# A change to a kernel

A Trainium2 kernel in Tile. Each change is traced through the code before it is run; then its result is given, and at the end why.

## The inputs

From the reference program:

~~~python
D_MODEL = 1024
BATCH = 1
SEQ = 1024
DEPTH = 2
CHUNK = 64
LEFT_CHUNKS = 8
BAND_CHUNKS = LEFT_CHUNKS + 1
BAND = BAND_CHUNKS * CHUNK
HEAD_DIM = 64
MIX_WIDTH = D_MODEL
RWKV_WIDTH = MIX_WIDTH // 2
ATT_WIDTH = MIX_WIDTH - RWKV_WIDTH
RWKV_HEADS = RWKV_WIDTH // HEAD_DIM
ATT_HEADS = ATT_WIDTH // HEAD_DIM
DECAY_LORA = 64
AAA_LORA = 64
GATE_LORA = 128
RWKV_COLS = 3 * RWKV_WIDTH + DECAY_LORA + AAA_LORA + GATE_LORA
IN_COLS = RWKV_COLS + 3 * ATT_WIDTH
MAX_REL = 2 * CHUNK
CONV_WIDTH = 31
D_FF = 4 * D_MODEL
NORM_EPS = 1e-6
LN_EPS = 1e-5
GN_EPS = 64e-5
kernel_name = "rwkv7_chunkattn_conformer_hybrid"
_drawn_inputs = setup_inputs
def setup_inputs(seed: int = 0) -> dict:
    key = jax.random.key(seed)
    ks = jax.random.split(key, 40)
    nrm = lambda i, shape, scale: jax.random.normal(ks[i], shape, jnp.float32) * scale
    gain = lambda i, n: 1.0 + 0.05 * jax.random.normal(ks[i], (n,), jnp.float32)
    return {
        "x": nrm(0, (BATCH, SEQ, D_MODEL), 1.0),
        "l0_norm_mix": gain(1, D_MODEL),
        "l0_w_in": nrm(2, (D_MODEL, IN_COLS), D_MODEL ** -0.5),
        "l0_shift_mu": jax.random.uniform(ks[3], (RWKV_COLS,), jnp.float32),
        "l0_w0": jax.random.uniform(ks[4], (RWKV_WIDTH,), jnp.float32, -6.0, 1.0),
        "l0_w2": nrm(5, (DECAY_LORA, RWKV_WIDTH), DECAY_LORA ** -0.5),
        "l0_a0": nrm(6, (RWKV_WIDTH,), 0.1),
        "l0_a2": nrm(7, (AAA_LORA, RWKV_WIDTH), AAA_LORA ** -0.5),
        "l0_g2": nrm(8, (GATE_LORA, RWKV_WIDTH), GATE_LORA ** -0.5),
        "l0_k_k": 0.85 + nrm(9, (RWKV_WIDTH,), 0.05),
        "l0_k_a": 1.0 + nrm(10, (RWKV_WIDTH,), 0.05),
        "l0_r_k": nrm(11, (RWKV_WIDTH,), 0.1),
        "l0_lnx_w": gain(12, RWKV_WIDTH),
        "l0_lnx_b": nrm(13, (RWKV_WIDTH,), 0.02),
        "l0_rel_bias": nrm(14, (ATT_HEADS, 2 * MAX_REL + 1), 0.5),
        "l0_w_out": nrm(15, (MIX_WIDTH, D_MODEL), MIX_WIDTH ** -0.5),
        "l0_norm_ffn": gain(16, D_MODEL),
        "l0_ffn_up": nrm(17, (D_MODEL, D_FF), D_MODEL ** -0.5),
        "l0_ffn_down": nrm(18, (D_FF, D_MODEL), D_FF ** -0.5),
        "l1_norm_mix": gain(19, D_MODEL),
        "l1_pw1": nrm(20, (D_MODEL, 2 * D_MODEL), D_MODEL ** -0.5),
        "l1_pw1_b": nrm(21, (2 * D_MODEL,), 0.02),
        "l1_dw": nrm(22, (CONV_WIDTH, D_MODEL), CONV_WIDTH ** -0.5),
        "l1_dw_b": nrm(23, (D_MODEL,), 0.02),
        "l1_ln_w": gain(24, D_MODEL),
        "l1_ln_b": nrm(25, (D_MODEL,), 0.02),
        "l1_pw2": nrm(26, (D_MODEL, D_MODEL), D_MODEL ** -0.5),
        "l1_pw2_b": nrm(27, (D_MODEL,), 0.02),
        "l1_norm_ffn": gain(28, D_MODEL),
        "l1_ffn_up": nrm(29, (D_MODEL, D_FF), D_MODEL ** -0.5),
        "l1_ffn_down": nrm(30, (D_FF, D_MODEL), D_FF ** -0.5),
        "final_norm": gain(31, D_MODEL),
    }
def setup_inputs(seed=0):
    import zlib
    import numpy as np
    out = dict(_drawn_inputs(seed))
    spreads = {}
    factors = {'l0_a0': 3.435,
     'l0_k_k': 2.949,
     'l0_lnx_w': 2.683,
     'l0_lnx_b': 6.647,
     'l1_norm_mix': 8.028,
     'l1_pw1_b': 18.493,
     'l1_dw_b': 15.161,
     'l1_ln_b': 7.519,
     'l1_pw2_b': 5.18,
     'l1_ln_w': 3.009}
    for name, (base, spread) in spreads.items():
        noise = np.random.default_rng([zlib.crc32(name.encode()), seed]).standard_normal(out[name].shape)
        drawn = base * np.exp(spread * noise) if base else spread * noise
        out[name] = __import__('jax').numpy.asarray(drawn.astype(out[name].dtype))
    for name, factor in factors.items():
        out[name] = (out[name] * factor).astype(out[name].dtype)
    return out
~~~

## The kernel

This version passes the check below. Parts that the changes do not touch are left out, as marked.

~~~python
import math
from contextlib import ExitStack, contextmanager, nullcontext
import concourse.bass as bass
import concourse.tile as tile
from concourse import mybir
from concourse._compat import with_exitstack
F32 = mybir.dt.float32
F32R = mybir.dt.float32r
AF = mybir.ActivationFunctionType
ALU = mybir.AluOpType
AX = mybir.AxisListType
P = 128
D = 1024
SEQ = 1024
T = 512
KT = 8
KH = 4
C = 64
RT = 256
NCH = RT // C
RW = 512
DFF = 4096
TAPS = 31
EXTW = 767
KEYS = 640
RING = 768
RWKV_TILES = 14
Q0, K0, V0 = 14, 18, 22
VECS = [
# ... lines 30 to 33 left out
VOFF = {}
# ... lines 35 to 38 left out
NVEC = _o
CONSTS = [("ident", 128), ("bones", 128), ("mask", 128), ("xinit", 128), ("scan1", NCH * (C + 1))]
COFF = {}
# ... lines 42 to 45 left out
NCONST = _o
LINE = 32
RUN = 6, 12, 6
def whole(n):
    return -(-n // LINE) * LINE
@with_exitstack
def encoder_trunk(ctx: ExitStack, tc: tile.TileContext, x, vecs, consts, ext, w2a2, g2, w_in, w_out,
                  up0, dn0, pw1, pw2, up1, dn1, out):
    nc = tc.nc
    PS = bass.MemoryType.PSUM
    cpool = ctx.enter_context(tc.tile_pool(name="cpool", bufs=1))
    xpool = ctx.enter_context(tc.tile_pool(name="xpool", bufs=8))
    spool = ctx.enter_context(tc.tile_pool(name="spool", bufs=8))
    wpool = ctx.enter_context(tc.tile_pool(name="wpool", bufs=2))
    dpool = ctx.enter_context(tc.tile_pool(name="dpool", bufs=2))
    tiny = ctx.enter_context(tc.tile_pool(name="tiny", bufs=1))
    dram = ctx.enter_context(tc.tile_pool(name="dram", bufs=1, space=bass.MemoryType.DRAM))
    ps = {}
    wide = [False]
    wb = [None]
    extra = [None]
    deferred = []
    def psum(tag):
        return ps[tag].tile([P, T], F32, tag=tag, name=tag)
    @contextmanager
    def banks(**counts):
        with ExitStack() as st:
            for tag, n in counts.items():
                ps[tag] = st.enter_context(tc.tile_pool(name="ps_" + tag, bufs=n, space=PS, reuse_waits="tile"))
            yield
    cst = cpool.tile([P, whole(NCONST)], F32, tag="cst", name="cst")
    nc.scalar.dma_start(cst[:, 0:P], consts[:, 0:P])
    nc.scalar.dma_start(cst[:, P:NCONST], consts[:, P:])
    vec = cpool.tile([P, whole(VOFF["dw"])], F32, tag="vec", name="vec")
    nc.scalar.dma_start(vec[:, 0 : VOFF["dw"]], vecs[:, 0 : VOFF["dw"]])
    def con(name, lo=0, n=None):
        n = dict(CONSTS)[name] if n is None else n
        return cst[:, COFF[name] + lo : COFF[name] + lo + n]
    def v(name, j):
        return vec[:, VOFF[name] + j : VOFF[name] + j + 1]
    ident, bones = con("ident"), con("bones")
    ones = cpool.tile([P, P], F32, tag="ones", name="ones")
    nc.gpsimd.memset(ones[:], 1.0)
    small = cpool.tile([P, LINE], F32, tag="small", name="small")
# ... lines 90 to 96 left out
    OMM = VOFF["dw"]
# ... lines 98 to 102 left out
    offd = cpool.tile([P, 4, 16], F32, tag="offd", name="offd")
# ... lines 104 to 107 left out
    cent = cpool.tile([P, C], F32, tag="cent", name="cent")
    nc.vector.tensor_tensor(out=cent[:], in0=ident[:, 0:C], in1=ident[:, C:P], op=ALU.add)
    nc.vector.tensor_scalar(cent[:], cent[:], -1.0 / C, None, op0=ALU.add)
    sfin = cpool.tile([P, 4, C], F32, tag="sfin", name="sfin")
    nc.gpsimd.memset(sfin[:], 0.0)
    pd = [dram.tile([P, SEQ], F32, tag=f"pd{i}", name=f"pd{i}") for i in range(Q0)]
    vd = dram.tile([SEQ, RW], F32, tag="vd", name="vd")
    ph = {i: dram.tile([P, SEQ], F32, tag=f"ph{i}", name=f"ph{i}") for i in range(Q0, V0)}
    pl = {i: dram.tile([P, SEQ], F32, tag=f"pl{i}", name=f"pl{i}") for i in range(Q0, V0)}
    yd = [dram.tile([P, SEQ], F32, tag=f"yd{i}", name=f"yd{i}") for i in range(KT)]
    xd = [[dram.tile([P, T], F32, tag=f"xd{h}_{i}", name=f"xd{h}_{i}") for i in range(KT)] for h in range(2)]
    level = {"run": 10, "support": 1_000_000, "mixer": 2_000_000, "attn": 3_000_000, "dense": 4_000_000}
    class At:
        def __init__(self, name):
            self.name = name
        def __enter__(self):
            self.save = tc.cur_priority
            tc.cur_priority = level[self.name]
        def __exit__(self, *a):
            level[self.name] = tc.cur_priority
            tc.cur_priority = self.save
    runs = {"n": 0, "size": 1, "head": None}
    def dense(*a, **k):
        lead = runs["n"] % runs["size"] == 0
        with At("dense" if lead else "run"):
            ins = nc.tensor.matmul(*a, **k)
        if lead:
            runs["head"] = ins
        else:
            tc.add_manual_dep(ins.ins, runs["head"].ins.name,
                              mybir.DependencyInfo(mybir.DependencyClass.NoSync, mybir.DependencyReason.DATA),
                              reason="dense steps in runs")
        runs["n"] += 1
    def run_of(n):
        runs.update(n=0, size=n)
    def boost():
        return At("support")
    def tmp(tag="t1"):
        return dpool.tile([P, T], F32, tag=tag, name=tag)
    def split(src, k, scale=None):
        pool = extra[0] if extra[0] is not None and k < 2 else spool
        hi = pool.tile([P, T], F32R, tag="xh", name="xh")
        lo = pool.tile([P, T], F32R, tag="xl", name="xl")
        if scale is None:
            nc.scalar.copy(hi[:], src)
            nc.vector.tensor_tensor(out=lo[:], in0=src, in1=hi[:].bitcast(F32), op=ALU.subtract)
        else:
            nc.scalar.activation(hi[:], src, AF.Copy, scale=scale)
            nc.vector.scalar_tensor_tensor(out=lo[:], in0=src, scalar=scale, in1=hi[:].bitcast(F32),
                                           op0=ALU.mult, op1=ALU.subtract)
        return hi, lo
    ALL = slice(0, T)
    class Stat:
        def __init__(self, pool=None, pre="", ps=None):
            self.acc, self.pool, self.pre, self.ps, self.r = None, pool or dpool, pre, ps or "d", None
        def add(self, src, cols=ALL):
            if self.acc is None:
                self.acc = self.pool.tile([P, T], F32, tag=self.pre + "acc", name="acc", bufs=1)
                nc.scalar.activation(self.acc[:], src, AF.Square)
            else:
                sq = self.pool.tile([P, T], F32, tag=self.pre + "t2", name="t2")
                nc.scalar.activation(sq[:, cols], src[:, cols], AF.Square)
                nc.vector.tensor_tensor(out=self.acc[:, cols], in0=self.acc[:, cols], in1=sq[:, cols], op=ALU.add)
        def sums(self, eps_col=0):
            q = psum("o" if wide[0] and self.ps == "d" else self.ps)
            with At("dense") if wide[0] else nullcontext():
                for j in range(4):
                    nc.tensor.matmul(q[:, j : j + 1], self.acc[:, j * P : (j + 1) * P], ones[:, 0:1], start=True, stop=True)
            c = tiny.tile([P, 4], F32, tag="rc", name="rc", bufs=4)
            nc.vector.tensor_scalar(c[:], q[:, 0:4], 1.0 / D, kc[:, eps_col : eps_col + 1], op0=ALU.mult, op1=ALU.add)
            nc.vector.reciprocal(out=c[:], in_=c[:])
            nc.scalar.activation(c[:], c[:], AF.Sqrt)
            self.part = q, c
        def spread(self):
            q, c = self.part
            with At("dense") if wide[0] else nullcontext():
                for j in range(4):
                    nc.tensor.transpose(q[:, j * P : (j + 1) * P], c[:, j : j + 1].to_broadcast([P, P]), ident)
            self.r = self.pool.tile([P, T], F32, tag=self.pre + "rstd", name="rstd", bufs=1)
            nc.scalar.copy(self.r[:], q[:])
        def rstd(self, eps_col=0):
            if self.r is None:
                self.sums(eps_col)
                self.spread()
            return self.r
    def weight_part(src, n):
        raw = wpool.tile([P, KH, P], F32, tag="wr", name="wr", bufs=4)
        nc.sync.dma_start(raw[:].rearrange("p a b -> p (a b)").rearrange("p (k n) -> p k n", n=n),
                          src.rearrange("(k p) n -> p k n", p=P))
        hi = wb[0].tile([P, KH, P], F32R, tag="wh", name="wh")
        lo = wb[0].tile([P, KH, P], F32R, tag="wl", name="wl")
        nc.scalar.copy(hi[:], raw[:])
        nc.vector.tensor_tensor(out=lo[:], in0=raw[:], in1=hi[:].bitcast(F32), op=ALU.subtract)
        return hi, lo
    def weights(w, row0, m):
        return [weight_part(w[row0 + k0 * P : row0 + (k0 + KH) * P, P * m : P * m + P], P) for k0 in range(0, KT, KH)]
    SPARE = ["d", "d", "a", "a"]
    def gemm(w, row0, mts, rhs, evac, st=None, first=(), taper=False, after=None, halves=False):
        mts = list(mts)
        step = 2 if wide[0] else 1
        units = [(mts[i : i + step], ALL) for i in range(0, len(mts), step)]
        late = st if wide[0] and st is not None and st.r is None else None
        if late is not None and len(units) > 2:
            units[2:3] = [([m], ALL) for m in units[2][0]]
        if taper:
            cuts = (slice(0, T // 2), slice(T // 2, T)) if halves else (ALL,)
            units[-1:] = [([m], c) for c in cuts for m in units[-1][0]]
        held, late_m, loaded = [], [], {}
        def tail():
            with boost():
                for m, c in late_m:
                    after(m, c)
            late_m.clear()
        def flush():
            with boost():
                for m, c, q in held:
                    evac(m, q, c)
            held.clear()
        def get(m):
            if m not in loaded:
                loaded[m] = weights(w, row0, m)
            return loaded[m]
        for i, (grp, cols) in enumerate(units):
            with boost():
                ws = [first[i]] if i < len(first) else [get(m) for m in grp]
            qs = [psum(SPARE[i] if first and i < len(SPARE) else "d") for _ in grp]
            for k in range(KT):
                if i == 1 and k == 6 and late is not None:
                    with boost():
                        late.spread()
                    flush()
                if k == KT // 2:
                    while deferred:
                        deferred.pop(0)()
                    if late_m:
                        tail()
                xh, xl = rhs[k]
                for q, parts in zip(qs, ws):
                    hi, lo = (a[:, k % KH, :] for a in parts[k // KH])
                    dense(q[:, cols], hi, xh[:, cols], start=(k == 0), stop=False)
                    dense(q[:, cols], hi, xl[:, cols], start=False, stop=False)
                    dense(q[:, cols], lo, xh[:, cols], start=False, stop=(k == KT - 1))
            held += [(m, cols, q) for m, q in zip(grp, qs)]
            if i == 0 and late is not None:
                with boost():
                    late.sums()
            else:
                flush()
            if after is not None:
                late_m += [(m, cols) for m in grp]
        if late_m:
            deferred.append(tail)
    IN_ORDER = [12, 13] + [t for j in range(4) for t in (j, 4 + j, 8 + j)] + list(range(14, 22))
    def load_x(h, xrp, out=None):
        raws = [xrp.tile([P, KT * P], F32, tag="xr", name="xr", bufs=4) for _ in range(4)]
        def fetch(lo, hi):
            for t in range(4):
                nc.sync.dma_start(raws[t][:, lo:hi], x[h * T + t * P : h * T + (t + 1) * P, lo:hi])
        first = []
        if h == 0:
            fetch(0, 2 * P)
            fetch(2 * P, T)
            first.append(weights(w_in, 0, IN_ORDER[0]))
            fetch(T, D)
            first.append(weights(w_in, 0, IN_ORDER[1]))
        else:
            fetch(0, D)
        xs, rhs = [], []
        st = Stat(pool=out, ps="c")
        for k in range(KT):
            q = psum("w" if k % 2 else "a") if h == 0 else psum("w")
            for t in range(4):
                nc.tensor.transpose(q[:, t * P : (t + 1) * P], raws[t][:, k * P : (k + 1) * P], ident)
            if h == 0:
                rhs.append(split(q[:], k, v("g0", k)))
                xt = xpool.tile([P, T], F32, tag="x", name="x")
                if k % 2:
                    nc.vector.tensor_copy(xt[:], q[:])
                else:
                    nc.scalar.copy(xt[:], q[:])
                xs.append(xt)
            else:
                xt = xrp.tile([P, T], F32, tag="xo", name="xo", bufs=2)
                nc.scalar.copy(xt[:], q[:])
                nc.sync.dma_start(xd[1][k][:], xt[:])
                st.add(xt[:])
        for xt in xs:
            st.add(xt[:])
        return xs, rhs, st, first
    def reload_x(h, lp):
        rhs = []
        with boost():
            for k in range(KT):
                xt = lp.tile([P, T], F32, tag="xo", name="xo", bufs=4)
                nc.sync.dma_start(xt[:], xd[h][k][:])
                rhs.append(split(xt[:], k, v("g0", k)))
        return rhs
    def w_in_gemm(h, rhs, st, first=()):
        def evac(m, q, cols):
            rstd = st.rstd()
            s = tmp("t1")
            if Q0 <= m < K0:
                nc.vector.scalar_tensor_tensor(out=s[:], in0=q[:], scalar=0.125, in1=rstd[:],
                                               op0=ALU.mult, op1=ALU.mult)
            else:
                nc.vector.tensor_tensor(out=s[:], in0=q[:], in1=rstd[:], op=ALU.mult)
            ts = slice(h * T, (h + 1) * T)
            if Q0 <= m < V0:
                hi = tmp("t2")
                nc.scalar.copy(hi[:].bitcast(F32R), s[:])
                nc.vector.tensor_tensor(out=s[:].bitcast(F32R), in0=s[:], in1=hi[:], op=ALU.subtract)
                nc.gpsimd.dma_start(ph[m][:, ts], hi[:])
                nc.gpsimd.dma_start(pl[m][:, ts], s[:])
            else:
                nc.gpsimd.dma_start(pd[m][:, ts], s[:])
        run_of(RUN[0])
        gemm(w_in, 0, IN_ORDER, rhs, evac, st, first)
        run_of(RUN[2])
        qs = [psum(tag) for tag in SPARE]
        for k in range(KT):
            with boost():
                hi, lo = (a[:].rearrange("p a b -> p (a b)")
                          for a in weight_part(w_in[k * P : (k + 1) * P, V0 * P : V0 * P + RW], RW))
            xh, xl = rhs[k]
            for t, q in enumerate(qs):
                ts = slice(t * P, (t + 1) * P)
                dense(q[:], xh[:, ts], hi, start=(k == 0), stop=False)
                dense(q[:], xl[:, ts], hi, start=False, stop=False)
                dense(q[:], xh[:, ts], lo, start=False, stop=(k == KT - 1))
        with boost():
            for t, q in enumerate(qs):
                s = tmp("t1")
                nc.scalar.activation(s[:], q[:], AF.Copy, scale=st.part[1][:, t : t + 1])
                nc.gpsimd.dma_start(vd[h * T + t * P : h * T + (t + 1) * P, :], s[:])
    def rwkv(h, rp, nbuf):
        keep = {}
        for n, w in (("xdt", C), ("wx", C + 1)):
            t = rp.tile([P, whole(NCH * w)], F32, tag=n, name=n)
            t = keep[n] = t[:, 0 : NCH * w].rearrange("p (c t) -> p c t", t=w)
            nc.gpsimd.memset(t, 0.0)
        for i in range(2):
            t = keep["xt", i] = rp.tile([P, NCH, 2, C], F32, tag=f"xt{i}", name=f"xt{i}")
            nc.gpsimd.memset(t[:], 0.0)
        units = []
        for tb in range(2 * h, 2 * h + 2):
            units += rwkv_block(tb, rp, nbuf, keep)
        n = len(units)
        for i in range(n + 2):
            gens = []
            if i >= 2:
                gens.append(units[i - 2][2]())
            if 1 <= i <= n:
                gens.append(units[i - 1][1]())
            if i < n:
                gens.append(units[i][0]())
            while gens:
                for g in list(gens):
                    try:
                        next(g)
                    except StopIteration:
                        gens.remove(g)
    def rwkv_block(tb, rp, nbuf, keep):
        t0 = tb * RT
        lora_in = {}
        def e(tag="e", bufs=6):
            return rp.tile([P, RT], F32, tag=tag, name=tag, bufs=bufs)
        def load_p(ct):
            t = rp.tile([P, whole(RT + 1)], F32, tag="pt", name="pt", bufs=2)
            if tb == 0:
                nc.gpsimd.memset(t[:, 0:1], 0.0)
                nc.sync.dma_start(t[:, 1 : RT + 1], pd[ct][:, 0:RT])
            else:
                nc.sync.dma_start(t[:, 0 : RT + 1], pd[ct][:, t0 - 1 : t0 + RT])
            return t
        def mix(ct, dst):
            t = load_p(ct)
            d = e()
            nc.scalar.activation(d[:], t[:, 1 : RT + 1], AF.Copy, scale=vec[:, OMM + ct : OMM + ct + 1])
            nc.vector.scalar_tensor_tensor(out=dst, in0=t[:, 0:RT], scalar=v("mu", ct), in1=d[:],
                                           op0=ALU.mult, op1=ALU.add)
        def bank():
            return psum("w")
        def rbank():
            return bank()[:, 0:RT]
        def vbank():
            return psum("v")[:, 0:RT]
        def cbank():
            return psum("c")
        def head_sums(q, src):
            for b in range(RT // P):
                nc.tensor.matmul(q[:, 2 * b : 2 * b + 2], src[:, b * P : (b + 1) * P], bones[:, 0 : C + 1 : C],
                                 start=True, stop=True)
            return tiny.tile([P, 4], F32, tag="hs", name="hs", bufs=3)
        def head_spread(q, r, wide):
            nc.scalar.copy(wide[:].rearrange("p (h c) -> p h c", c=C), r[:].unsqueeze(2).to_broadcast([P, 4, C]))
            for b in range(RT // P):
                nc.tensor.transpose(q[:, b * P : (b + 1) * P], wide[:, b * P : (b + 1) * P], ident)
        def shared():
            xwa = e()
            mix(12, xwa[:])
            nc.scalar.activation(xwa[0:64, :], xwa[0:64, :], AF.Tanh)
            sg = rp.tile([P, RT], F32, tag="sg", name="sg", bufs=2)
            mix(13, sg[:])
            nc.scalar.activation(sg[:], sg[:], AF.Tanh, scale=0.5)
            nc.vector.tensor_scalar(sg[:], sg[:], 0.5, 0.5, op0=ALU.mult, op1=ALU.add)
            lora_in["sg"] = sg
            for i, s in enumerate((slice(0, C), slice(C, P))):
                o = slice(C - C * i, P - C * i)
                st = lora_in[i] = rp.tile([P, RT], F32R, tag=f"xl{i}", name=f"xl{i}", bufs=1)
                nc.scalar.copy(st[s, :], xwa[s, :])
                nc.vector.tensor_tensor(out=st[o, :], in0=xwa[s, :], in1=st[s, :].bitcast(F32), op=ALU.subtract)
        def prep(hp, u):
            if not lora_in:
                shared()
                yield
            wx = keep["wx"]
            cs = slice(P * hp, P * hp + P)
            r, k = e(), e()
            mix(hp, r[:])
            mix(4 + hp, k[:])
            vp = rp.tile([P, RT], F32, tag="vp", name="vp", bufs=nbuf - 1)
            mix(8 + hp, vp[:])
            yield
            wps = rbank()
            aps = rbank()
            for i, q in enumerate((wps, aps)):
                nc.tensor.matmul(q, lora[i][:, cs], lora_in[i][:], start=True, stop=False)
                nc.tensor.matmul(q, lora[2 + i][:, cs], lora_in[i][:], start=False, stop=True)
            d3 = lambda a: a.rearrange("p (c t) -> p c t", t=C)
            tw = e()
            nc.scalar.activation(tw[:], wps, AF.Tanh, bias=half[:, hp : hp + 1], scale=0.5)
            ta = e()
            nc.scalar.activation(ta[:], aps, AF.Tanh, bias=half[:, 4 + hp : 5 + hp], scale=0.5)
            nc.scalar.activation(wx[:, :, 1 : C + 1], d3(tw[:]), AF.Exp, bias=kc[:, 3:4], scale=c1)
            dx = rp.tile([P, whole(NCH * (C + 1))], F32, tag="dx", name="dx", bufs=1)
            dx = dx[:, 0 : NCH * (C + 1)].rearrange("p (c t) -> p c t", t=C + 1)
            nc.vector.tensor_tensor_scan(dx.rearrange("p c t -> p (c t)"), wx.rearrange("p c t -> p (c t)"),
                                         con("scan1"), 0.0, ALU.mult, ALU.add)
            dinv = e()
            nc.vector.reciprocal(out=d3(dinv[:]), in_=dx[:, :, 1 : C + 1])
            dc = tiny.tile([P, NCH], F32, tag="dc", name="dc", bufs=3)
            nc.gpsimd.tensor_copy(dc[:], dx[:, :, C])
            yield
            ksq = e()
            nc.scalar.activation(ksq[:], k[:], AF.Square, scale=v("k_k", hp))
            sps = rbank()
            inv = head_sums(sps, ksq)
            nc.scalar.activation(inv[:], sps[:, 0:4], AF.Sqrt)
            nc.vector.tensor_scalar(inv[:], inv[:], 1e-12, None, op0=ALU.max)
            nc.vector.reciprocal(out=inv[:], in_=inv[:])
            yield
            head_spread(sps, inv, e())
            yield
            kkn = e()
            nc.vector.scalar_tensor_tensor(out=kkn[:], in0=k[:], scalar=v("k_k", hp), in1=sps,
                                           op0=ALU.mult, op1=ALU.mult)
            ar = rp.tile([P, NCH, 2 * C], F32, tag="ar", name="ar", bufs=nbuf)
            nc.vector.scalar_tensor_tensor(out=ar[:, :, 0:C], in0=d3(kkn[:]), scalar=-1.0, in1=dx[:, :, 0:C],
                                           op0=ALU.mult, op1=ALU.mult)
# ... lines 467 to 469 left out
            bk = rp.tile([P, NCH, 2 * C], F32, tag="bk", name="bk", bufs=nbuf - 1)
# ... lines 471 to 487 left out
            bv = rp.tile([P, RT], F32, tag="bv", name="bv", bufs=nbuf)
            nc.vector.tensor_tensor(out=bv[:], in0=bps, in1=vp[:], op=ALU.mult)
            yield
            g = rp.tile([P, NCH, 2, 2, C], F32, tag="g", name="g", bufs=nbuf)
# ... lines 492 to 504 left out
            msc = dram.tile([2, 16, 16, 16], F32, tag=f"msc{tb}{hp}", name="msc")
# ... lines 506 to 510 left out
            nb = rp.tile([P, 16 * 16], F32, tag="nb", name="nb", bufs=nbuf - 1)
# ... lines 512 to 517 left out
        def invert(u):
            hp, g, nb = u["hp"], u["g"], u["nb"]
            xi = rp.tile([P, 4, 16], F32, tag="xi", name="xi", bufs=1)
# ... lines 521 to 523 left out
            fold = rp.tile([P, 8, 16], F32, tag="pr", name="fold", bufs=1)
# ... lines 525 to 529 left out
            for r in range(8):
                n = 2 * r + 2
                pr = rp.tile([P, 2, 4, 16], F32, tag="pr", name="pr", bufs=1)
# ... lines 533 to 538 left out
                    yield
            xsc = dram.tile([2, 16, 16, 16], F32, tag=f"xsc{tb}{hp}", name="xsc")
            x0 = xsc[:]
            for hd in range(2):
                nc.sync.dma_start(bass.AP(tensor=x0.tensor, offset=x0.offset + 4096 * hd,
                                          ap=[[64, 4], [256, 16], [1, 64]]),
                                  xi[C * hd : C * hd + C, :, :].rearrange("p a b -> p (a b)"))
            xd16 = keep["xdt"]
            for hd in range(2):
                for b in range(4):
                    p0 = 64 * hd + 16 * b
                    nc.sync.dma_start(xd16[p0 : p0 + 16, :, 16 * b : 16 * b + 16],
                                      xsc[hd, 4 * b : 4 * b + 4, :, :].rearrange("i j r -> j i r"))
            xn = e("e2", 2)
            nc.vector.transpose(out=xn[:], in_=xd16.rearrange("p c t -> p (c t)"))
            blk = lambda a: a.rearrange("p (c t) -> p c t", t=C)
            hs = [slice(0, C), slice(C, P)]
            tq = vbank()
            for c in range(NCH):
                for hd, s in enumerate(hs):
                    nc.tensor.matmul(tq[s, c * C : c * C + C], g[s, c, 0, hd, :], xn[s, c * C : c * C + C],
                                     start=True, stop=True)
            yield
            at = rp.tile([P, RT], F32, tag="at", name="at", bufs=1)
            nc.vector.tensor_tensor(out=blk(at[:]), in0=blk(tq),
                                    in1=offd[:].rearrange("p a b -> p (a b)").unsqueeze(1).to_broadcast([P, NCH, C]),
                                    op=ALU.mult)
            rhs = xd16
            for i in range(3):
                uq = vbank()
                for c in range(NCH):
                    for s in hs:
                        nc.tensor.matmul(uq[s, c * C : c * C + C], at[s, c * C : c * C + C], rhs[s, c, :],
                                         start=True, stop=True)
                yield
                if i < 2:
                    rhs = blk(e("e2", 2)[:])
                    nc.vector.tensor_tensor(out=rhs, in0=blk(uq), in1=xd16, op=ALU.add)
            xt = u["xt"] = keep["xt", hp % 2]
            for hd, s in enumerate(hs):
                nc.vector.tensor_tensor(out=xt[s, :, hd, :], in0=blk(uq)[s, :, :], in1=xd16[s, :, :], op=ALU.add)
        def stacks(u):
            bk, vp = u["bk"], u["vp"]
            bkt = rp.tile([P, NCH, 2, C], F32, tag="bkt", name="bkt", bufs=nbuf - 1)
            vs = rp.tile([P, 2, 2, NCH, C], F32, tag="vs", name="vs", bufs=nbuf - 1)
            u.update(bkt=bkt, vs=vs)
            tp = psum("v")
            for c in range(NCH):
                nc.tensor.transpose(tp[:, c * P : (c + 1) * P], bk[:, c, :], ident)
            nc.scalar.copy(bkt[:].rearrange("p c h t -> p (c h t)"), tp[:])
            yield
            tp = vbank()
            halves = ((0, slice(0, C), slice(C, P)), (1, slice(C, P), slice(0, C)))
            for c in range(NCH):
                for hd, s, o in halves:
                    nc.tensor.matmul(tp[o, c * C : c * C + C], vp[s, c * C : c * C + C], cent[s, :], start=True, stop=True)
            for hd, s, o in halves:
                nc.scalar.copy(vs[o, :, hd, :, :].rearrange("p k c t -> p k (c t)"),
                               tp[o, :].unsqueeze(1).to_broadcast([C, 2, RT]))
            yield
        def late(u):
            g, ar, hp = u["g"], u["ar"], u["hp"]
            for hd in range(2):
                s = slice(64 * hd, 64 * hd + 64)
                nc.scalar.copy(g[s, :, 0, hd, :], ar[s, :, 0:C])
        def chain(u):
            hp, g, ar, dc, bkt, vs, xt = (u[n] for n in ("hp", "g", "ar", "dc", "bkt", "vs", "xt"))
            uv, sv = vs[:, 0, :, :, :], vs[:, 1, :, :, :]
            hs = [slice(0, 64), slice(64, 128)]
            for hd in range(2):
                nc.vector.tensor_copy(sv[hs[hd], hd, 0, :], sfin[hs[hd], hp, :])
            cb = cbank()
            zp, up, sp = cb[:, 0:P], cb[:, 0:C], cb[:, P : 2 * P]
            own = [slice(0, C), slice(C, P)]
            for c in range(NCH):
                nc.tensor.matmul(zp, g[:, c, 0, :, :].rearrange("p h t -> p (h t)"), sv[:, :, c, :], start=True, stop=True)
                zs = rp.tile([P, C], F32, tag="zs", name="zs", bufs=2)
                nc.vector.tensor_copy(zs[hs[0], :], zp[hs[0], own[0]])
                nc.scalar.copy(zs[hs[1], :], zp[hs[1], own[1]])
                nc.tensor.matmul(up, xt[:, c, :, :].rearrange("p h t -> p (h t)"), zs[:], start=True, stop=True)
                nc.vector.tensor_copy(uv[hs[0], 0, c, :], up[hs[0], :])
                nc.scalar.copy(uv[hs[1], 1, c, :], up[hs[1], :])
                sd = rp.tile([P, C], F32, tag="sd", name="sd", bufs=1)
                for hd in range(2):
                    nc.scalar.activation(sd[hs[hd], :], sv[hs[hd], hd, c, :], AF.Copy, scale=dc[hs[hd], c : c + 1])
                nc.tensor.matmul(sp, bkt[:, c, :, :].rearrange("p h t -> p (h t)"), uv[:, :, c, :], start=True, stop=True)
                for hd in range(2):
                    dst = sv[hs[hd], hd, c + 1, :] if c + 1 < NCH else sfin[hs[hd], hp, :]
                    nc.vector.scalar_tensor_tensor(out=dst, in0=sp[hs[hd], own[hd]], scalar=dc[hs[hd], c : c + 1],
                                                   in1=sd[hs[hd], :], op0=ALU.mult, op1=ALU.add)
                yield
            yp = cb[:, RT : 2 * RT]
            chunks = [(c, slice(c * C, c * C + C)) for c in range(NCH)]
            for c, cc in chunks:
                for hd in range(2):
                    nc.tensor.matmul(yp[hs[hd], cc], sv[hs[hd], hd, c, :], ar[hs[hd], c, C : 2 * C],
                                     start=(c == 0), stop=False)
            for c, cc in chunks:
                for hd in range(2):
                    nc.tensor.matmul(yp[hs[hd], cc], uv[:, hd, c, :], g[:, c, 1, hd, :],
                                     start=False, stop=(c == NCH - 1))
            y = e("e3", 2)
            nc.scalar.copy(y[:], yp)
            yield
            u["y"] = y
        def finish(u):
            hp, yc, bv = u["hp"], u["y"], u["bv"]
            sq = e("e3", 2)
            nc.scalar.activation(sq[:], yc[:], AF.Square)
            vq = vbank()
            rs = head_sums(vq, sq)
            nc.scalar.activation(rs[:], vq[:, 0:4], AF.Sqrt, bias=kc[:, 2:3], scale=1.0 / C)
            nc.vector.reciprocal(out=rs[:], in_=rs[:])
            yield
            head_spread(vq, rs, e("e3", 2))
            nc.vector.scalar_tensor_tensor(out=yc[:], in0=yc[:], scalar=v("lnx_w", hp), in1=vq,
                                           op0=ALU.mult, op1=ALU.mult)
            nc.vector.scalar_tensor_tensor(out=yc[:], in0=yc[:], scalar=v("lnx_b", hp), in1=bv[:],
                                           op0=ALU.add, op1=ALU.add)
            gp = vbank()
            nc.tensor.matmul(gp, g2s[:, P * hp : P * hp + P], lora_in["sg"][:], start=True, stop=True)
            nc.vector.tensor_tensor(out=yc[:], in0=yc[:], in1=gp, op=ALU.mult)
            nc.gpsimd.dma_start(yd[hp][:, t0 : t0 + RT], yc[:])
        def stage2(u):
            yield from stacks(u)
            yield from invert(u)
            late(u)
        def stage3(u):
            yield from chain(u)
            yield from finish(u)
        out = []
        for hp in range(4):
            u = {}
            out.append((lambda hp=hp, u=u: prep(hp, u), lambda u=u: stage2(u), lambda u=u: stage3(u)))
        return out
    def attention(h, ap):
        ql = ap.tile([P, 2, P], F32, tag="ql", name="ql")
        nc.gpsimd.memset(ql[C:P, 0, :], 0.0)
        nc.gpsimd.memset(ql[0:C, 1, :], 0.0)
        for hp in range(4):
            kk = ap.tile([P, 2, RING], F32, tag="kk", name="kk", bufs=1)
            heads = lambda a: a.rearrange("(hd p) t -> p hd t", p=C)
            def load_keys(j, n):
                at = slice(j * P % RING, j * P % RING + n * P)
                src = slice(j * P, (j + n) * P)
                for hd, s in enumerate((slice(0, C), slice(C, P))):
                    o = slice(C - C * hd, P - C * hd)
                    nc.sync.dma_start(kk[s, hd, at], ph[K0 + hp][s, src])
                    nc.sync.dma_start(kk[o, hd, at], pl[K0 + hp][s, src])
            vts = {}
            def keys(j):
                vt = ap.tile([P, P], F32, tag="vt", name="vt", bufs=6)
                nc.sync.dma_start(vt[:], vd[j * P : (j + 1) * P, hp * P : (hp + 1) * P])
                vts[j] = vt
            bias = []
            for hd in range(2):
                b = ap.tile([P, KEYS], F32, tag=f"bias{hd}", name=f"bias{hd}")
                hh = 2 * hp + hd
                e0 = extd[hh][:]
                nc.sync.dma_start(b[:], bass.AP(tensor=e0.tensor, offset=e0.offset + P - 1, ap=[[EXTW, P], [1, KEYS]]))
                nc.gpsimd.memset(b[0:64, KEYS - 64 : KEYS], -1e30)
                nc.gpsimd.memset(b[64:128, 0:64], -1e30)
                bias.append(b)
            for qi in range(4):
                p = 4 * h + qi
                k0 = max(0, p - 4)
                qq = ap.tile([P, 2, P], F32, tag="qq", name="qq", bufs=2)
# ... lines 706 to 720 left out
                for hd in range(2):
                    pt = ap.tile([P, KEYS], F32, tag="pt", name="pt", bufs=3)
                    st = tiny.tile([P, 8], F32, tag="st", name="st", bufs=4)
                    for i, (lo, hi) in enumerate(cuts):
                        sb = psum("a")
                        at = (k0 * P + lo) % RING
                        ks = slice(at, at + hi - lo)
# ... lines 728 to 743 left out
                for hd in range(2):
                    pT = ap.tile([P, KEYS], F32, tag="pt", name="pT", bufs=3)
                    for j0 in range(0, nkt, 4):
                        q = psum("a")
                        n = min(4, nkt - j0)
                        for j in range(n):
                            nc.tensor.transpose(q[:, j * P : (j + 1) * P], pr[hd][:, (j0 + j) * P : (j0 + j + 1) * P], ident)
                        nc.scalar.copy(pT[:, j0 * P : (j0 + n) * P], q[:, 0 : n * P])
                    pts.append(pT)
                ob = psum("a")
                for j in range(nkt):
                    for hd in range(2):
# ... lines 756 to 758 left out
                yo = ap.tile([P, P], F32, tag="yo", name="yo", bufs=1)
                nc.vector.tensor_copy(yo[:], ob[:, 0:P])
                nc.gpsimd.dma_start(yd[4 + hp][:, p * P : (p + 1) * P], yo[:])
    def fetch_x(h):
        xs = []
        for k in range(KT):
            t = xpool.tile([P, T], F32, tag="x", name="x")
            nc.sync.dma_start(t[:], xd[h][k][:])
            xs.append(t)
        return xs
    def stash_x(h, xs):
        for k in range(KT):
            nc.gpsimd.dma_start(xd[h][k][:], xs[k][:])
    def residual_gemm(w, row0, rhs, xs, bias=None, last=None, taper=False, after=None, halves=False):
        def evac(m, q, cols):
            if bias is None:
                nc.vector.tensor_tensor(out=xs[m][:, cols], in0=q[:, cols], in1=xs[m][:, cols], op=ALU.add)
            else:
                nc.vector.scalar_tensor_tensor(out=xs[m][:], in0=q[:], scalar=v(bias, m), in1=xs[m][:],
                                               op0=ALU.add, op1=ALU.add)
            if last is not None:
                last(m, cols)
        gemm(w, row0, range(KT), rhs, evac, taper=taper, after=after, halves=halves)
    def norm_collect(xs, gname):
        st = Stat()
        rhs = [None] * KT
        def last(m, cols):
            if gname is not None:
                rhs[m] = split(xs[m][:], m, v(gname, m))
            st.add(xs[m][:], cols)
        return st, rhs, last
    def mixer_out(h, xs, mp):
        with boost():
            rhs = []
            for k in range(KT):
                t = mp.tile([P, T], F32, tag="mh", name="mh")
                nc.sync.dma_start(t[:], yd[k][:, h * T : (h + 1) * T])
                rhs.append(split(t[:], k))
        st, nrhs, last = norm_collect(xs, "g1")
        residual_gemm(w_out, 0, rhs, xs, last=last)
        return nrhs, st
    def ffn(xs, rhs, rst, up, dn, mp, nxt, out_to=None, late=None):
        st, nrhs, last = norm_collect(xs, nxt)
# ... lines 802 to 806 left out
        def evac(m, q, cols):
            rstd = rst.rstd()
            t = tmp("t1")
            nc.vector.scalar_tensor_tensor(out=t[:], in0=q[:], scalar=0.0, in1=rstd[:], op0=ALU.max, op1=ALU.mult)
            sq = tmp("t2")
            nc.scalar.activation(sq[:], t[:], AF.Square)
            hi = mp.tile([P, T], F32R, tag="mh", name="mh")
            nc.scalar.activation(hi[:], t[:], AF.Square)
            lo = mp.tile([P, T], F32R, tag="ml", name="ml")
            nc.vector.tensor_tensor(out=lo[:], in0=sq[:], in1=hi[:].bitcast(F32), op=ALU.subtract)
            mids[m // KT][m % KT] = (hi, lo)
        done = 0
        for grp in range(groups):
# ... lines 820 to 823 left out
            upto = min((grp + 1) * KT + ahead, DFF // P)
            gemm(up, 0, range(done, upto), rhs, evac, rst)
            done = upto
            residual_gemm(dn, grp * D, mids[grp], xs, last=last if end else None, taper=end and nxt is None,
                          after=out_to.add if end and out_to is not None else None,
                          halves=out_to is not None and out_to.final)
        return nrhs, st
    def glu(h, rhs, st, up):
        us = [None] * KT
        hold = {}
        def evac(m, q, cols):
# ... lines 835 to 839 left out
            else:
# ... lines 841 to 844 left out
                u = up.tile([P, T + TAPS - 1], F32, tag="u", name="u", bufs=8)
# ... lines 846 to 851 left out
        gemm(pw1, 0, [m for j in range(KT) for m in (j, KT + j)], rhs, evac, st)
        return us
    def conv(us, up):
        cs = []
        acc = up.tile([P, T], F32, tag="cmean", name="cmean", bufs=1)
        for j in range(KT):
            c = up.tile([P, T], F32, tag="cv", name="cv", bufs=8)
# ... lines 859 to 868 left out
            cs.append(c)
        return cs, acc
    def conv_norm(cs, acc, up):
        mp = psum("w")
        with At("dense"):
            nc.tensor.matmul(mp[:], ones[:], acc[:], start=True, stop=True)
        st = Stat(up, "c", "w")
        for j in range(KT):
            nc.vector.scalar_tensor_tensor(out=cs[j][:], in0=mp[:], scalar=-1.0 / D, in1=cs[j][:],
# ... lines 878 to 884 left out
    def pw2_block(cs, xs):
        with boost():
            rhs = [split(cs[k][:], k) for k in range(KT)]
        st, nrhs, last = norm_collect(xs, "g3")
        residual_gemm(pw2, 0, rhs, xs, bias="pw2_b", last=last)
        return nrhs, st
    class Out:
        def __init__(self, h, xs, op, final):
            self.h, self.xs, self.op, self.final, self.st = h, xs, op, final, None
            self.o = [None] * 8
            self.r = tiny.tile([P, 4], F32, tag="orst", name="orst", bufs=2)
        def add(self, m, cols):
            n = tmp("t1")
            nc.scalar.activation(n[:, cols], self.xs[m][:, cols], AF.Copy, scale=v("gf", m))
            q = psum("o")
            c2, j = divmod(m, 4)
            ts = range(cols.start // P, cols.stop // P)
# ... lines 902 to 904 left out
            for t in ts:
                if self.o[4 * c2 + t] is None:
                    self.o[4 * c2 + t] = self.op.tile([P, T + TAPS - 1], F32, tag="u", name="u", bufs=8)
# ... lines 908 to 914 left out
        def finish(self):
            with boost():
                self.write(range(4))
        def write(self, ts):
            q = psum("o")
            for t in ts:
                with At("dense"):
# ... lines 922 to 935 left out
    with banks(d=2, w=2, v=1, c=1, a=2), tc.tile_pool(name="lop", bufs=1) as lop, tc.tile_pool(name="wp1", bufs=4) as wb[0]:
        lora = [lop.tile([P, RW], F32R, tag=f"lora{i}", name=f"lora{i}") for i in range(4)]
        for i in range(2):
            nc.gpsimd.memset(lora[2 + i][C - C * i : P - C * i, :].bitcast(F32), 0.0)
        g2s = lop.tile([P, RW], F32, tag="g2s", name="g2s")
        nc.scalar.dma_start(g2s[:], g2)
        bs = ExitStack()
        bp = bs.enter_context(tc.tile_pool(name="bp", bufs=1, reuse_waits="tile"))
        with tc.tile_pool(name="xrp", bufs=4, reuse_waits="tile") as xrp:
            with boost():
                xa, ra, sa, first = load_x(0, xrp)
                for i, s in enumerate((slice(0, C), slice(C, P))):
                    raw = xrp.tile([P, RW], F32, tag=f"lr{i}", name="lr", bufs=1)
# ... lines 949 to 956 left out
            es = xrp.tile([8, KT * P], F32, tag="xr", name="es", bufs=4)
            nc.sync.dma_start(es[:, 0:EXTW], ext)
            rows = dram.tile([8, EXTW], F32, tag="rows", name="rows")
            nc.sync.dma_start(rows[:], es[:, 0:EXTW])
            extd = []
            for i in range(8):
                t = dram.tile([P, EXTW + 1], F32, tag=f"ext{i}", name=f"ext{i}")
# ... lines 964 to 966 left out
        with ExitStack() as es:
            rp, ap, lp = (es.enter_context(tc.tile_pool(name=n, bufs=1, reuse_waits="tile")) for n in ("rp", "ap", "lp"))
# ... lines 969 to 974 left out
        with tc.tile_pool(name="mp", bufs=8, reuse_waits="tile") as mp, tc.tile_pool(name="rp2", bufs=1, reuse_waits="tile") as rp, tc.tile_pool(name="ap2", bufs=1, reuse_waits="tile") as ap:
# ... lines 976 to 985 left out
    with banks(d=5, w=1, o=2), tc.tile_pool(name="wp2", bufs=8, reuse_waits="tile") as wb[0], tc.tile_pool(name="mp2", bufs=10, reuse_waits="tile") as mp, tc.tile_pool(name="sx", bufs=4, reuse_waits="tile") as extra[0], tc.tile_pool(name="up", bufs=1, reuse_waits="tile") as up:
        dwt = up.tile([P, KT * TAPS], F32, tag="dwt", name="dwt")
        nc.scalar.dma_start(dwt[:], vecs[:, VOFF["dw"] : NVEC])
        halo = up.tile([P, KT, TAPS - 1], F32, tag="halo", name="halo")
        nc.gpsimd.memset(halo[:], 0.0)
        us = glu(0, r, s, up)
        with At("mixer"):
            ca, sca = conv(us, up)
        with boost():
            xb = fetch_x(1)
        r, s = mixer_out(1, xb, mp)
        r, s = ffn(xb, r, s, up0, dn0, mp, "g2", late=lambda: conv_norm(ca, sca, up))
        stash_x(1, xb)
        us = glu(1, r, s, up)
        with boost():
            xa = fetch_x(0)
        r, s = pw2_block(ca, xa)
        with At("mixer"):
            cb, scb = conv(us, up)
        o = Out(0, xa, up, False)
        ffn(xa, r, s, up1, dn1, mp, None, o, late=lambda: conv_norm(cb, scb, up))
        deferred.append(o.finish)
        with boost():
            xb = fetch_x(1)
        r, s = pw2_block(cb, xb)
        ffn(xb, r, s, up1, dn1, mp, None, Out(1, xb, up, True))
        deferred.pop()()
_INS = ["x", "vecs", "consts", "ext", "w2a2", "g2", "w_in", "w_out", "up0", "dn0", "pw1", "pw2", "up1", "dn1"]
_OUTS = [((1024, 1024), "float32")]
def _layout(i):
# ... lines 1016 to 1034 left out
    xi = np.zeros((P, 4, 32))
# ... lines 1036 to 1043 left out
    ext = np.pad(f("l0_rel_bias")[:, ::-1], ((0, 0), (EXTW - 256, 0)), mode="edge")[:, :EXTW]
    return {
        "x": f("x").reshape(SEQ, D), "vecs": vecs, "consts": consts, "ext": ext,
        "w2a2": np.concatenate([f("l0_w2"), f("l0_a2")], axis=0), "g2": f("l0_g2"),
# ... lines 1048 to 1050 left out
def kernel(**inputs):
# ... lines 1052 to 1059 left out
    for name in _INS:
        a = _np.ascontiguousarray(data[name])
        arrays[f"in_{name}_dram"] = a
        args.append(nc.dram_tensor(f"in_{name}_dram", a.shape, _mybir.dt.from_np(a.dtype), kind="ExternalInput").ap())
    for i, (shape, dtype) in enumerate(_OUTS):
        dt = _mybir.dt.from_np(_np.dtype(dtype))
        args.append(nc.dram_tensor(f"out_{i}_dram", shape, dt, kind="ExternalOutput").ap())
    with _tile.TileContext(nc) as tc:
        encoder_trunk(tc, *args)
    r = _run(nc, [arrays], core_ids=[0])
    return r.results[0]["out_0_dram"].reshape(1, SEQ, D)
~~~

## The check

Each version is built for the chip and then run in the instruction-level simulator with its race detector on. The run must end, and the outputs must be finite and agree with the reference within bounds. A version can fail by a data race, a semaphore race, a deadlock, NaN or inf, wrong values, a read of memory that it has not written, or a refusal by the build. The simulator fills memory that was never written with NaN and refuses most reads of bytes that still belong to an earlier tile. Tile gives a tile its slot at its first write; tiles of one tag take their slots in the order in which the code first writes them, while other ready work may be reordered; a deadlock over slots is found when the kernel is built. The race detector takes semaphore waits and drains, with what follows from them, as order. Queue order serves between TensorE's matmuls and transposes, except in the row-tile case below; on another engine it does not order a compute instruction's write after an earlier compute instruction's read, whatever the distance. It also counts as data races, when nothing orders them, two engines on one PSUM bank and 32-partition quadrant, reads included; two matmuls from different row tiles of one tiling mode into one bank and quadrant; and two Pool instructions in which different Q7 cores both read or both write the same 16 partitions, the cores being counted from each operand's start partition. A wait on an engine's compute instruction covers its earlier compute instructions. Most reads of SBUF or PSUM bytes last written under another tensor's name are refused, padding included.

## Change 1, to the kernel above

~~~diff
--- before.py
+++ after.py
@@ -273,7 +273,7 @@
         else:
             fetch(0, D)
         xs, rhs = [], []
-        st = Stat(pool=out, ps="c")
+        st = Stat(pool=out, ps="v")
         for k in range(KT):
             q = psum("w" if k % 2 else "a") if h == 0 else psum("w")
             for t in range(4):
@@ -348,6 +348,7 @@
         for i in range(2):
             t = keep["xt", i] = rp.tile([P, NCH, 2, C], F32, tag=f"xt{i}", name=f"xt{i}")
             nc.gpsimd.memset(t[:], 0.0)
+        keep["cb"] = psum("c")
         units = []
         for tb in range(2 * h, 2 * h + 2):
             units += rwkv_block(tb, rp, nbuf, keep)
@@ -391,8 +392,8 @@
             return bank()[:, 0:RT]
         def vbank():
             return psum("v")[:, 0:RT]
-        def cbank():
-            return psum("c")
+        def cbank(hp):
+            return keep["cb"][:, RT * (hp % 2) : RT * (hp % 2) + RT]
         def head_sums(q, src):
             for b in range(RT // P):
                 nc.tensor.matmul(q[:, 2 * b : 2 * b + 2], src[:, b * P : (b + 1) * P], bones[:, 0 : C + 1 : C],
@@ -607,7 +608,7 @@
             hs = [slice(0, 64), slice(64, 128)]
             for hd in range(2):
                 nc.vector.tensor_copy(sv[hs[hd], hd, 0, :], sfin[hs[hd], hp, :])
-            cb = cbank()
+            cb = cbank(hp)
             zp, up, sp = cb[:, 0:P], cb[:, 0:C], cb[:, P : 2 * P]
             own = [slice(0, C), slice(C, P)]
             for c in range(NCH):
@@ -627,7 +628,7 @@
                     nc.vector.scalar_tensor_tensor(out=dst, in0=sp[hs[hd], own[hd]], scalar=dc[hs[hd], c : c + 1],
                                                    in1=sd[hs[hd], :], op0=ALU.mult, op1=ALU.add)
                 yield
-            yp = cb[:, RT : 2 * RT]
+            yp = vbank()
             chunks = [(c, slice(c * C, c * C + C)) for c in range(NCH)]
             for c, cc in chunks:
                 for hd in range(2):
~~~

### Trace

1. The hunks in order.
 - `load_x`: the statistics tile moves from PSUM tag `c` to `v`. Both have one bank under `banks(d=2, w=2, v=1, c=1, a=2)`.
 - `rwkv`: one `psum("c")` is kept for the whole call.
 - `cbank(hp)`: returns columns 0:256 or 256:512 of that tile.
 - `chain`: calls `cbank(hp)`.
 - `chain`: `yp` moves from the upper half of its `c` tile to a new `v` tile.

2. Do the statistics fit in `v`? `sums` writes `q[:, j:j+1]` for j=0..3, the vector engine reads `q[:, 0:4]`, and `spread` overwrites 512 columns before `nc.scalar.copy(self.r[:], q[:])`. With `wide[0]` false, `rstd()` emits both together, and none of these operations asks for another `v` tile. The `o` substitution tests for `"d"`, which neither the old nor the new tag matches. This closes.

3. Are the kept halves wide enough? For hp=0 the base is 0, for hp=1 it is 256, for hp=2 it is 0 and for hp=3 it is 256. `zp` takes 128 columns, `up` the first 64, and `sp` columns 128:256 of the slice, which ends at 256 exactly. The name is bound before any generator runs, and the slot is taken at the first `zp` write.

4. Can one half damage the other? Every `zp`, `up` and `sp` matmul has `start=True, stop=True`. A start clears written bits over the bank and quadrants, but the Trainium skill's PSUM page says it keeps the data. No accumulation group remains open in `c`. At c=0, 1 and 3, `zp` is copied into `zs` before `up` overwrites it, and the `up` copies precede the next `zp`. These accesses are tracked on one tile, and same-bank pairs of different engines are serialized within it. No race appears.

5. Is `yp` accumulated correctly in `v`? For c=0, each head starts its own 64 partitions, which are separate quadrants. For c=1..3, the columns have clear bits and are overwritten. The second loop then adds to them. Head 0 and head 1 share no quadrant. Shape 128 by 256 fits one bank, and `nc.scalar.copy(y[:], yp)` is the only reader. The values agree.

6. What order do the `v` tiles take? In a middle trip, the generators advance as chain(u), stage2(u+1), prep(u+2). Round 1 codes chain c=0 and the transpose `tp` of `stacks(u+1)`. Round 2 codes chain c=1 and the second `tp = vbank()`, followed by the copies into `vs`. Rounds 3 and 4 code chain c=2 and c=3. Round 5 codes `yp = vbank()`. Thus the second `tp` of u+1 precedes `yp` of u in the single-slot tag `v`.

7. Does releasing that `tp` need anything from chain(u)? Its readers are `nc.scalar.copy(vs[o, :, hd, :, :]...)`, and `vs` has `bufs=nbuf - 1`. The last readers of `vs(u)` are the `yp` matmuls, through `sv[hs[hd], hd, c, :]` and `uv[:, hd, c, :]`. With nbuf=2 there is one `vs` slot. Then `tp(u+1)` waits for its copy, that copy waits for `vs(u)`, `vs(u)` waits for `yp(u)`, and `yp(u)` waits for the `v` slot held by `tp(u+1)`. This is a closed cycle. Previously `yp` was in `c`, so the chain could finish while `tp` held `v`.

8. Does nbuf=3 close it? Then `vs(u+1)` needs the slot of `vs(u-1)`, whose `yp` precedes in `v` order, so no cycle exists. The calls to `rwkv` are left out. `ar`, `g` and `bv` span three stages and use `nbuf`, while `vs` and `bkt` span two and use `nbuf - 1`. So 3 is the full depth and 2 the reduced depth. The parameter exists for two calls in different pools, the second beside the eight-deep `mp`. A depth of 2 in at least one call is likely but not printed.

9. Other holders of `v`: the first `tp` needs `bkt`, whose old reader is the last `sp` matmul in bank `c`, so it does not need `yp`. In `invert`, `tq` and `uq` feed `at`, `e2` and `xt`; `xt` of the same parity waits on chain(u-1) only. The `y` tile in `e3` waits on the previous `finish`, whose `gp` is earlier in `v`. These close.

10. Weighing: arithmetic, columns, written bits and bank order hold. The one fault followed to a failure is the slot cycle of step 7 between `v` and `vs`. It is certain at the first overlapping pair of units where nbuf is 2, and absent at 3. The forecast is a deadlock found by the build, with the unseen depth as the remaining doubt.

Verdict before the run: it deadlocks (chance of passing: 36 in 100).

### Result

The version deadlocked.

~~~text
DeadlockException: Deadlock detected!
Tile vs_6293 (needed by I-6570, InstTensorCopy from kernel.py::610) is waiting for a slot of tag 'vs' (without tag= or offset=, a tile's tag is its name) of pool 'rp2' (bufs=1); all of that tag's slots are held by vs_6076.
Tile ar_6482 (needed by I-6484, InstTensorTensor from kernel.py::468) is waiting for a slot of tag 'ar' (without tag= or offset=, a tile's tag is its name) of pool 'rp2' (bufs=2); all of that tag's slots are held by ar_6031, ar_6207.
Tile xi_6962 (needed by I-6963, InstTensorTensor from kernel.py::523) is waiting for a slot of tag 'xi' (without tag= or offset=, a tile's tag is its name) of pool 'rp2' (bufs=1); all of that tag's slots are held by xi_6665.
Tile v_6437 (needed by I-6438, InstMatmult from kernel.py::560) is waiting for a slot of tag 'v' (without tag= or offset=, a tile's tag is its name) of pool 'ps_v' (bufs=1); all of that tag's slots are held by v_6331.
Tile pt_6894 (needed by I-6895, InstDMACopy from kernel.py::381) is waiting for a slot of tag 'pt' (without tag= or offset=, a tile's tag is its name) of pool 'rp2' (bufs=2); all of that tag's slots are held by pt_6606, pt_6887.
Tile bv_6518 (needed by I-6519, InstTensorTensor from kernel.py::490) is waiting for a slot of tag 'bv' (without tag= or offset=, a tile's tag is its name) of pool 'rp2' (bufs=2); all of that tag's slots are held by bv_6048, bv_6235.
Tile vp_6605 (needed by I-6610, InstTensorScalarPtr from kernel.py::387) is waiting for a slot of tag 'vp' (without tag= or offset=, a tile's tag is its name) of pool 'rp2' (bufs=1); all of that tag's slots are held by vp_6312.
Tile wr_12876 (needed by I-12877, InstDMACopy from kernel.py::195) is waiting for a slot of tag 'wr' (without tag= or offset=, a tile's tag is its name) of pool 'wpool' (bufs=4); all of that tag's slots are held by wr_12793, wr_12799, wr_12805, wr_12811.
[cut]
~~~

## Trying a fix

Step 7 found this cycle. In pool 'rp2', 'vs' has bufs=1: vs_6293 waits for vs_6076, while v_6437 and tag 'v' wait behind v_6331. The printed message is cut. `yp` needs space outside `v`; its own unit's 256 columns of the kept bank are then spent.

~~~diff
--- before.py
+++ after.py
@@ -629,5 +629,5 @@
                                                    in1=sd[hs[hd], :], op0=ALU.mult, op1=ALU.add)
                 yield
-            yp = vbank()
+            yp = cb[:, 0:RT]
             chunks = [(c, slice(c * C, c * C + C)) for c in range(NCH)]
             for c, cc in chunks:
~~~

`yp` no longer queues behind the next unit's `tp`, so `vs` can be released. It overwrites `zp`, `up` and `sp` only after their readers. The new risk is a start from the other half inside the open `yp` group; the next `zp` follows the `y` copy, because accesses by two engines to one bank of one tile are serialized. The statistics in `v`, traced at left-out lines, remain a smaller doubt. Chance of passing: 83 in 100.

The patched version passed the check.

The pass confirms that `yp` needs no `v` slot: it overwrites its unit's spent 256 columns of `c`. The patched version, not run on a chip, cures the fault for the check. It gives up the move of `yp` to `v` and keeps the shared bank and its halves. The order of the next `zp` after the `y` copy was argued, not tested alone. `bufs=nbuf` for `vs` would be another place; whether the space suffices is unproven.

## Why change 1 failed

The deciding rule is that a tag gives out its slots in first-write order, and a slot is freed only after its tile's last use. It comes from the check's text and the build's message. Before the change `yp` lay in the chain's own `c` tile, so the last readers of `vs` could run whatever held `v`.

On a chip. The build stops while the instructions are being ordered, so no program exists and nothing reaches a chip.

The trace in hindsight. Step 7 decided it and holds. Step 8 took the depth from left-out calls; the message settles it at 2 for `rp2`, since `ar` has bufs=2 there and `vs` one fewer. Step 9 closed `tq` without placing it against `yp` in the queue for `v`; the message shows `tq` waiting, and the cycle is the same in either order. Its vector waiter on `vs` is the `sfin` copy in `chain`, another writer of that tile. The pass bears out steps 2 and 3. Step 5's `yp` in `v` was never run, and step 4's remark that no group stays open in `c` describes the failing version: in the patched version `yp` is such a group, between a unit's last `sp` and its `y` copy.

To carry over. When a tile moves to a tag with few slots shared by interleaved generators, list that tag's first writes in code order. Then check whether an earlier holder's evacuation waits for a slot that is released only by instructions that write the moved tile, as the `yp` matmuls do for `vs`, or that come after them, at the smallest buffer depth used.
